# A change to a kernel

A Trainium2 kernel in raw Bass. Each change is traced through the code before it is run; then its result is given, and at the end why.

## The inputs

From the reference program:

~~~python
D_MODEL = 1024
BATCH = 1
SEQ = 256
DEPTH = 1
CONV_DIM = 512
CONV_WIDTH = 31
GLA_HEADS = 4
GLA_DK = 128
GLA_DV = 256
GLA_LOWRANK = 16
GLA_TAU = 16.0
GLA_CHUNK = 64
QK_DIM = GLA_HEADS * GLA_DK
V_DIM = GLA_HEADS * GLA_DV
N_BRANCH = 2
N_GROUPS = 4
EXPERTS_PER_GROUP = 8
N_EXPERTS = N_GROUPS * EXPERTS_PER_GROUP
TOP_K = 2
D_EXPERT = 512
EPS = 1e-6
N_MOD = 6
IN_SIZES = (2 * CONV_DIM, QK_DIM, QK_DIM, V_DIM, V_DIM, GLA_LOWRANK, N_BRANCH * D_MODEL)
IN_DIM = 2 * CONV_DIM + 2 * QK_DIM + 2 * V_DIM + GLA_LOWRANK + N_BRANCH * D_MODEL
DEPTH_2 = 2
D_MIX = D_MODEL
HEAD_DIM = 64
RWKV_WIDTH = D_MIX // 2
RWKV_HEADS = RWKV_WIDTH // HEAD_DIM
MOBA_WIDTH = D_MIX - RWKV_WIDTH
MOBA_HEADS = MOBA_WIDTH // HEAD_DIM
DECAY_LORA = 64
ICLR_LORA = 64
GATE_LORA = 128
RWKV_PROJ = 3 * RWKV_WIDTH + DECAY_LORA + ICLR_LORA + GATE_LORA
MOBA_PROJ = 3 * MOBA_WIDTH
D_PROJ = RWKV_PROJ + MOBA_PROJ
LNX_EPS = 64e-5
MOBA_BLOCK = 256
MOBA_TOPK = 3
MOBA_Q_CHUNK = 16
MEM_LEN = 256
def setup_inputs(seed=0):
    out = dict(first_inputs(seed))
    for name, value in second_inputs(seed + 1).items():
        if name != "x":
            out[name + "_2"] = value
    return out
def setup_inputs(seed=0):
    import zlib
    import numpy as np
    out = dict(_drawn_inputs(seed))
    spreads = {}
    factors = {'g_norm1': 3.083,
     'b_dw': 6.805,
     'g_conv_ln': 5.958,
     'b_conv_ln': 8.0,
     'b_conv_pw': 8.0,
     'b_a2': 8.0,
     'g_gla_norm': 5.902,
     'b_router_g': 8.0,
     'b_router_e': 8.0,
     'final_norm_g_2': 2.861,
     'ffn1_norm_g_2': 4.603,
     'mix_norm_g_2': 3.033,
     'rwkv_a0_2': 3.18,
     'rwkv_k_k_2': 4.798,
     'rwkv_k_a_2': 3.936,
     'rwkv_ln_g_2': 5.639,
     'rwkv_ln_b_2': 6.058,
     'xattn_norm_g_2': 8.0,
     'mem_norm_g_2': 8.0,
     'ffn2_norm_g_2': 5.871}
    for name, (base, spread) in spreads.items():
        noise = np.random.default_rng([zlib.crc32(name.encode()), seed]).standard_normal(out[name].shape)
        drawn = base * np.exp(spread * noise) if base else spread * noise
        out[name] = jnp.asarray(drawn.astype(out[name].dtype))
    for name, factor in factors.items():
        out[name] = (out[name] * factor).astype(out[name].dtype)
    return out
~~~

## The kernel

This version passes the check below. Parts that the changes do not touch are left out, as marked.

~~~python
import concourse.bass as bass
from concourse import mybir
import itertools
from contextlib import ExitStack
import numpy as np
F32 = mybir.dt.float32
ALU = mybir.AluOpType
ACT = mybir.ActivationFunctionType
AX = mybir.AxisListType
P = 128
SEQ = 256
D = 1024
KD = D // P
NT = SEQ // P
# ... lines 15 to 19 left out
GH, GDK, GDV, LOWRANK, TAU = 4, 128, 256, 16, 16.0
# ... lines 21 to 23 left out
HD = 64
NH = 8
RB = 32
XH, XHD = 4, 256
# ... lines 28 to 31 left out
EYE = 0
ONES = 1
LEV = 2
UPPER = 9
UPPER_EQ = 10
# ... lines 37 to 70 left out
NDIST = 3 * P
# ... lines 72 to 107 left out
PAIRS = NE // 2
PIECES = 12
HALF = SLOT // 2
UP_MOE, DOWN_MOE = 4 * PAIRS, 2 * PAIRS
def build(nc, a, out):
    ctx = ExitStack()
    with ctx:
        def sem(name):
            return ctx.enter_context(nc.semaphore(name))
        def sb(name, shape, where=None):
            return (where or ctx).enter_context(nc.sbuf_tensor(name, [P] + shape, F32))
        bank = [ctx.enter_context(nc.psum_tensor(f"bank{n}", [P, 512], F32)) for n in range(8)]
        x = sb("x", [NT, D])
        xT = sb("xT", [KD, SEQ])
        xs = sb("xs", [NT, D])
        ring = sb("ring", [SLOTS, SLOT])
        K = sb("K", [NCONST, P])
# ... lines 125 to 128 left out
        rstd = sb("rstd", [8])
        eye = K[:, EYE, :]
# ... lines 131 to 136 left out
        r_psum = sem("r_psum")
        r_ready = sem("r_ready")
# ... lines 139 to 141 left out
        rstd_ready = sem("rstd_ready")
# ... lines 143 to 145 left out
        xT_act = sem("xT_act")
        xT_dve = sem("xT_dve")
# ... lines 148 to 154 left out
        def slot_w(s, k, n):
            return ring[:, s, 0:k * n].rearrange("p (k n) -> p k n", k=k)
        class Steps:
# ... lines 158 to 162 left out
            def sync(self, back=0):
                self.eng.wait_ge(self.s, self.base + self.n - back)
            def loop(self, count, per, start=0):
                outer = self.base + self.n
                with self.eng.Fori(0, count) as i:
                    self.base, self.n = outer + i * per, 0
                    yield i
                    assert self.n == per, (self.n, per)
                self.base, self.n = outer + count * per, 0
# ... lines 172 to 181 left out
        def norm_sums(act, n):
            row_sums()
            act.wait_ge(rstd_ready, n + 1)
            nc.scalar.activation(strided(xs[:, 0, :], n), by_chunk(x[:, 0, :], n), ACT.Copy,
                                 scale=rstd[:, 0:1]).then_inc(xs_act, 1)
# ... lines 187 to 221 left out
        XT_BLOCK1, XT_NORM = 3, 4
# ... lines 223 to 232 left out
        def chunk_ready(pe, l, j, k):
            s, i = {0: (xT_act, 2), 1: (xT_act, 2), 2: (xT_dve, 1), 3: (xT_dve, 2),
                    4: (xT_act, 3), 5: (xT_act, 4), 6: (xT_dve, 3), 7: (xT_dve, 4)}[k]
            pe.wait_ge(s, l * (4 * XT_NORM) + (XT_BLOCK1 + XT_NORM * j + i))
        def spread_rstd(pe, e, where):
            pe.wait_ge(rstd_ready, e + 1)
            for t in range(NT):
                last = nc.tensor.matmul(where[:, t * P:(t + 1) * P], rstd[:, t:t + 1].to_broadcast([P, P]), eye,
                                        start=True, stop=True)
            last.then_inc(r_psum, 1)
# ... lines 243 to 270 left out
        AT = sb("AT", [3, GH * P], mix)
# ... lines 272 to 347 left out
        hid_up = sem("hid_up")
        hid_silu = sem("hid_silu")
        hid_h = sem("hid_h")
# ... lines 351 to 381 left out
        def taken(pe, g):
            if g in BY_DVE:
                pe.wait_ge(proj_dve, BY_DVE.index(g) + 1)
            else:
                pe.wait_ge(proj_act, BY_ACT.index(g) + 1)
        ph2 = ExitStack()
        lc = sb("lc", [NC2], ph2)
        gap = sb("gap", [168], ph2)
        memT = sb("memT", [KD, SEQ], ph2)
# ... lines 391 to 398 stand in the diff
        lw = sb("lw", [4, SEQ], mix2)
        cw = sb("cw", [4, SEQ], mix2)
        aT = sb("aT", [4, SEQ], mix2)
# ... lines 402 to 450 left out
        bias_dram = nc.dram_tensor("bias_by_distance", (NH, P, NDIST), F32)
        up_full = {s: sem(f"up_full{s}") for s in (1, 3)}
# ... lines 453 to 460 left out
        shifted = sem("shifted")
        lo_ready = sem("lo_ready")
        lora_psum = sem("lora_psum")
# ... lines 464 to 469 stand in the diff
        rk_ready = sem("rk_ready")
        dec2_ready = sem("dec2_ready")
        e_ready = sem("e_ready")
# ... lines 473 to 512 left out
        def wait_piece(eng, j, base=(0,) * SLOTS, turn=0):
# ... lines 514 to 531 left out
        def sync1(sp):
# ... lines 533 to 559 left out
            def expert_piece(e2, p):
                m, half, e = p // 4, (p // 2) % 2, p % 2
                if m < 2:
                    src = a[("w1", "w3")[m]][0, e2 + e].rearrange("(p k) n -> p k n", p=P)
                    sp.dma_start(up_rows(p), src[:, 4 * half:4 * half + 4, :]).then_inc(moe_full[p // 2], 16)
                else:
                    src = a["w2"][0, e2 + e].rearrange("(p k) n -> p k n", p=P)
# ... lines 567 to 1165 left out
            def up(n):
                pe.wait_ge(xg_act, n + 1)
                pe.wait_ge(xg_dve, n + 1)
                for m in range(2):
                    if m == 1:
                        pe.wait_ge(whotT_ready, n + 1)
                    for half in range(2):
                        pe.wait_ge(moe_full[2 * m + half], n * 32 + 32)
                        for k in range(4):
                            for e in range(2):
                                last = nc.tensor.matmul(bank[2 + m][e * CAP:(e + 1) * CAP, :],
                                                        xg[:, 4 * half + k, e * CAP:(e + 1) * CAP],
                                                        up_rows(4 * m + 2 * half + e)[:, k, :],
                                                        start=(half == 0 and k == 0), stop=(half == 1 and k == 3))
                        last.then_inc(hid_up, 1)
# ... lines 1181 to 1198 left out
            def down(n):
                pe.wait_ge(hT_ready, n + 1)
                pe.wait_ge(xg_act, n + 2)
                pe.wait_ge(xg_dve, n + 2)
                for c in range(4):
                    if c % 2 == 0:
                        pe.wait_ge(moe_full[4 + c // 2], n * 32 + 32)
                    for half in range(2):
                        for e in range(2):
                            last = nc.tensor.matmul(bank[half][e * CAP:(e + 1) * CAP, :],
                                                    hTg[:, c * P + e * CAP:c * P + (e + 1) * CAP],
                                                    down_rows(8 + 2 * (c // 2) + e)[:, c % 2,
                                                                                    half * 512:(half + 1) * 512],
                                                    start=(c == 0), stop=(c == 3))
                    if c % 2 == 1:
                        last.then_inc(hid_down, 1)
# ... lines 1215 to 1231 left out
        def tensor_dense(pe):
            with pe.Fori(0, PAIRS) as n:
                def up(g):
                    e, hh = g // 2, g % 2
                    if g >= 2:
                        pe.wait_ge(h_ready, n * 4 + (g - 1))
                    for m in range(2):
                        for half in range(2):
                            pe.wait_ge(moe_full[2 * m + half], n * 32 + 32)
                        for c in range(2):
                            for k in range(KD):
                                w = up_rows(4 * m + 2 * (k // 4) + e)[:, k % 4, :].rearrange("p (q c) -> p c q", c=4)
                                last = nc.tensor.matmul(bank[2 * (g % 2) + m][:, c * SEQ:(c + 1) * SEQ],
                                                        w[:, 2 * hh + c, :], xT[:, k, :],
                                                        start=(k == 0), stop=(k == KD - 1))
                                if g == 3 and (m, c, k) in ((0, 1, 7), (1, 0, 0), (1, 1, 4)):
                                    last.then_inc(hid_up, 1)
                    last.then_inc(dense_up, 1)
                def down(e):
                    pe.wait_ge(h_ready, n * 4 + (2 * e + 2))
                    pe.wait_ge(moe_taken, n * 2 + (e + 1))
                    for half in range(2):
                        pe.wait_ge(moe_full[4 + half], n * 32 + 32)
                    for t in range(NT):
                        for half in range(2):
                            for c in range(4):
                                f = (c % 2) * SEQ + t * P
                                last = nc.tensor.matmul(bank[4 + 2 * t + half][:, :], hT[:, 2 * e + c // 2, f:f + P],
                                                        down_rows(8 + 2 * (c // 2) + e)[:, c % 2,
                                                                                        half * 512:(half + 1) * 512],
                                                        start=(c == 0), stop=(c == 3))
                                if (e, t, half, c) == (0, 0, 0, 0):
                                    last.then_inc(hid_up, 1)
                                if (e, t, half, c) == (1, 1, 1, 2):
                                    last.then_inc(hid_down, 1)
                    last.then_inc(hid_down if e else dense_down, 1)
# ... lines 1268 to 1294 left out
        def scalar_gathered(act):
            def gathered(n):
                act.wait_ge(xg_psum, n * 2 + 1)
                for k in range(4):
                    last = nc.scalar.activation(xg[:, k, :], bank[0][:, k * P:(k + 1) * P], ACT.Identity,
                                                scale=mcol[:, 3, k:k + 1], bias=mcol[:, 2, k:k + 1])
# ... lines 1301 to 1317 left out
        def vector_moe(dve, st):
# ... lines 1319 to 1342 left out
            prod = rt[:, :, 96:128]
# ... lines 1344 to 1415 left out
        def vector_gathered(dve):
# ... lines 1417 to 1447 left out
            for i in st.loop(PAIRS // 2, 4):
                for q in range(2):
# ... lines 1450 to 1453 left out
                    dve.wait_ge(hid_up, n * 4 + 4)
# ... lines 1455 to 1467 left out
        def vector_dense(dve, st):
            for n in st.loop(PAIRS, 6):
                def hidden(g):
                    dve.wait_ge(moe_silu, n * 4 + g + 1)
                    nc.vector.tensor_tensor(hT[:, g, :], sg[:, g % 2, :], bank[2 * (g % 2) + 1][:, :],
                                            ALU.mult).then_inc(h_ready, 1)
                def take(e):
# ... lines 1475 to 1479 left out
                    for t in range(NT):
                        for half in range(2):
                            cs = slice(half * 512, (half + 1) * 512)
                            ins = nc.vector.scalar_tensor_tensor(
# ... lines 1484 to 1486 left out
                            if (t, half) == (1, 1):
                                ins.then_inc(moe_taken, 1)
                            else:
                                st(ins)
                for g in range(4):
                    hidden(g)
# ... lines 1493 to 1499 left out
        J_FFN1, J_MIX, J_KV, J_MIXOUT, J_XQ, J_XO, J_FFN2 = 0, 22, 30, 35, 37, 39, 42
# ... lines 1501 to 1503 left out
        def slot_of(j):
            return (1 + j) % SLOTS
        def uses_before(j):
            return sum(1 for i in range(j) if i not in J_SKIPPED and slot_of(i) == slot_of(j))
        LAYER_USES = [sum(1 for j in range(PER_LAYER) if j not in J_SKIPPED and slot_of(j) == s)
                      for s in range(SLOTS)]
        MP, MP_DVE, MP_ACT = 13, 11, 2
        N_HEADS, N_LORA = 8, 8
# ... lines 1512 to 1517 stand in the diff
                ("B", 1, "R", 1), ("K", 1, "R", 1)]
        MAT_BANK = [2, 3, 6, 3, 6, 6, 4, 6, 4, 4, 4, 6, 4, 6]
        MAT_POS = [0, 2, 1, 3, 9, 11, 4, 5, 10, 12, 6, 7, 8, 13]
# ... lines 1521 to 1523 left out
        def mats_by_dve(idx):
            return 2 * (0, 2, 1, 3, 10, 11, 12, 8, 9, 13).index(idx) + 2
        def mat_bank(idx, e):
            return bank[MAT_BANK[idx] + (0 if idx in (1, 3) else e)]
        def mat_done(l, idx, e):
# ... lines 1529 to 1534 stand in the diff
            return s
        def heads4(t):
            return t.rearrange("p (h t) -> p h t", t=P)
        def sync2(sp):
            def load(s, src, k, n):
                sp.dma_start(slot_w(s, k, n), src).then_inc(w_full[s], 16)
            def ffn_piece(l, name, g, p, s):
                if p == 0:
                    w = a[name + "_w_in_2"][l].rearrange("(k p) n -> p k n", p=P)
                    dst = slot_w(s, KD, 512)
                    sp.dma_start(dst[:, :, 0:256], w[:, :, bass.ds(g * 256, 256)]).then_inc(w_full[s], 16)
                    sp.dma_start(dst[:, :, 256:512], w[:, :, bass.ds(g * 256 + D_FF, 256)]).then_inc(up_full[s], 16)
# ... lines 1547 to 1549 left out
            def ffn(l, n):
                f = l * 2 + n
                name = ("ffn1", "ffn2")[n]
                j0 = (J_FFN1, J_FFN2)[n]
# ... lines 1554 to 1559 left out
                with sp.Fori(0, 4) as i:
                    for p in range(SLOTS):
                        if p % 2 == 0:
                            sp.wait_ge(hid_up, f * FB + i * 2 + (UP_MOE + p // 2 + 1))
                        else:
                            sp.wait_ge(hid_down, f * FB + i * 2 + (DOWN_MOE + p // 2 + 1))
                        sp.sem_inc(sp_passed, 1)
                        ffn_piece(l, name, i * 2 + (2 + p // 2), p % 2, slot_of(j0 + p))
                for p in range(2):
                    if p == 0:
                        sp.wait_ge(hid_up, f * FB + (UP_MOE + 9))
                    else:
                        sp.wait_ge(hid_down, f * FB + (DOWN_MOE + 9))
                    sp.sem_inc(sp_passed, 1)
                    ffn_piece(l, name, 10, p, slot_of(j0 + p))
            def before_layer(l, p):
                if p == 0:
                    sp.wait_ge(hid_up, l * (2 * FB) + UP_MOE)
                    sp.sem_inc(sp_passed, 1)
                elif p == 1:
                    sp.wait_ge(hid_down, l * (2 * FB) + (DOWN_MOE - 1))
                    sp.sem_inc(sp_passed, 1)
                elif p == 3:
                    sp.wait_ge(hid_down, l * (2 * FB) + DOWN_MOE)
                    sp.sem_inc(sp_passed, 1)
            def read(l, j):
                if j in J_SKIPPED:
                    j -= SLOTS
                if j < J_MIX:
                    if j % 2 == 0:
                        sp.wait_ge(hid_up, l * (2 * FB) + (UP_MOE + j // 2 + 1))
                    else:
                        sp.wait_ge(hid_down, l * (2 * FB) + (DOWN_MOE + j // 2 + 1))
# ... lines 1593 to 1621 left out
        def pool2(pool):
            norm_rstd(pool, N_FINAL)
            pool.wait_ge(x_ready, 3)
            src = bass.AP(bias_dram, P - 1, [[NDIST - 1, P], [P * NDIST, NH], [1, SEQ]])
            pool.dma_start(biasT[:, :, :], src).then_inc(bias_loaded, 16)
            for l in range(DEPTH_2):
                norm_rstd(pool, l * 4 + 4)
                pool.wait_ge(lc_loaded, (l + 1) * 64)
                pool.wait_ge(xT_act, l * (4 * XT_NORM) + (XT_BLOCK1 + XT_NORM))
                pool.wait_ge(xT_dve, l * (4 * XT_NORM) + (XT_BLOCK1 + XT_NORM))
# ... lines 1632 to 1651 left out
                pool.wait_ge(xT_act, l * (4 * XT_NORM) + (XT_BLOCK1 + 4 * XT_NORM))
                pool.wait_ge(xT_dve, l * (4 * XT_NORM) + (XT_BLOCK1 + 4 * XT_NORM))
# ... lines 1654 to 1659 left out
            pool.dma_start(gf2_row[:, :], a["final_norm_g_2"].partition_broadcast(P)).then_inc(mem_loaded, 16)
            norm_rstd(pool, 12)
            pool.wait_ge(lc_loaded, DEPTH_2 * 64)
        def tensor2(pe):
# ... lines 1664 to 1717 stand in the diff
                if m < 11:
                    s = wait_piece2(pe, J_MIX + m // 2, l)
                    w = slot_w(s, KD, 512)
                    for c in range(2):
                        col = (m % 2) * 256 + c * P
                        for k in range(KD):
                            if (m, c) == (0, 0):
                                chunk_ready(pe, l, 1, k)
                            last = nc.tensor.matmul(b[:, c * SEQ:(c + 1) * SEQ], w[:, k, col:col + P], xT[:, k, :],
                                                    start=(k == 0), stop=(k == KD - 1))
                else:
                    t = m - 11
                    for part in range(2):
                        s = wait_piece2(pe, J_MIX + 5 + part, l)
                        w = slot_w(s, KD, 512)[:, :, 256:512] if part == 0 else slot_w(s, KD, 256)
                        for k in range(KD):
                            last = nc.tensor.matmul(b[:, part * 256:(part + 1) * 256], xT[:, k, t * P:(t + 1) * P],
                                                    w[:, k, :], start=(k == 0), stop=(k == KD - 1))
                last.then_inc(proj_full, 1)
                if m == 0:
                    spread_rstd(pe, l * 4 + 5, bank[7])
# ... lines 1739 to 1795 left out
            def mats(l, idx, es=(0, 1)):
# ... lines 1797 to 1814 left out
                lhs, lc_, rhs, rc_ = MATS[idx]
# ... lines 1816 to 1833 left out
            def moba_attention(l):
# ... lines 1835 to 1842 left out
                def turned(h):
                    pe.wait_ge(at_p, l * N_AT + (h + 1))
                    if h >= 2:
                        pe.wait_ge(at_tc, l * N_AT + (h - 1))
                    b = bank[6 + h % 2]
                    for c, (dst, src) in enumerate(((0, 0), (P, P), (2 * P, 2 * P))):
                        last = nc.tensor.transpose(b[:, dst:dst + P], sm[:, h % 2, src:src + P], eye)
                    last.then_inc(at_t, 1)
# ... lines 1851 to 1882 left out
            def rwkv_heads(l):
# ... lines 1884 to 1913 left out
                first, cross_, second = slice(0, P), slice(P, 2 * P), slice(2 * P, 3 * P)
# ... lines 1915 to 2013 left out
            def cross_attention(l):
# ... lines 2015 to 2037 left out
                def turned(h):
                    pe.wait_ge(at_p, l * N_AT + (NH + h + 1))
                    if h >= 2:
                        pe.wait_ge(at_tc, l * N_AT + (NH + h - 1))
                    for t in range(NT):
                        for m in range(2):
                            last = nc.tensor.transpose(bank[6 + h % 2][:, m * SEQ + t * P:m * SEQ + (t + 1) * P],
                                                       sx[:, h % 2, t * SEQ + m * P:t * SEQ + (m + 1) * P], eye)
                    last.then_inc(at_t, 1)
# ... lines 2047 to 2063 left out
                to_tokens(l, xT, J_XO, out_psum, 4)
            for l in range(DEPTH_2):
                raw_transposes(pe, l * 4 + 4)
                ffn(l, 0)
# ... lines 2068 to 2078 left out
                ffn(l, 1)
        def scalar2(act, st):
            def ffn(l, n):
                f = l * 2 + n
                gain = column(lc, C2, ("ffn1_g", "ffn2_g")[n])
# ... lines 2084 to 2103 stand in the diff
                                            scale=column(lc, C2, "k_k")[:, k:k + 1]))
                st.sync()
                nc.scalar.activation(flat(cw[:, :, :]), flat(kk[:, :, :]), ACT.Square).then_inc(kk_sq, 1)
                act.wait_ge(shifted, l * 7 + 7)
                nc.scalar.activation(pT[0:64, 12, :], pT[0:64, 12, :], ACT.Tanh).then_inc(lo_ready, 1)
                nc.scalar.activation(pT[:, 13, :], pT[:, 13, :], ACT.Sigmoid).then_inc(lo_ready, 1)
                for m in range(11, 13):
                    act.wait_ge(proj_full, l * MP + (G_N + m + 1))
                    nc.scalar.activation(vm[:, m - 11, :], bank[m % 8][:, :], ACT.Copy,
                                         scale=rstd[:, m - 11:m - 10]).then_inc(proj_act, 1)
# ... lines 2114 to 2120 left out
                    for n in range(2):
                        t = flat(bon[:, 2 * n:2 * n + 2, :])
                        nc.scalar.activation(t, t, ACT.Exp, scale=-0.5).then_inc(kk_rs, 1)
# ... lines 2124 to 2135 left out
                for t in range(NT):
                    act.wait_ge(lora_psum, l * N_LORA + (t + 7))
                    nc.scalar.activation(vt[:, t, :], bank[6 + t][:, :], ACT.Copy).then_inc(lora_act, 1)
                act.wait_ge(dec2_ready, l + 1)
                nc.scalar.activation(E3, E1, ACT.Exp, scale=KAPPA).then_inc(e_ready, 1)
                act.wait_ge(e_ready, l * 4 + 1)
                nc.scalar.activation(E1, E1, ACT.Exp, scale=-KAPPA).then_inc(e_ready, 1)
                nc.scalar.activation(flat(lw[:, :, :]), flat(lw[:, :, :]), ACT.Exp, scale=-KAPPA).then_inc(e_ready, 1)
                nc.scalar.activation(small[:, 0:4], small[:, 0:4], ACT.Exp, scale=-KAPPA).then_inc(e_ready, 1)
# ... lines 2145 to 2152 left out
                def take_kv(g):
                    act.wait_ge(kv_psum, l * 8 + (g + 1))
                    dst = flat(k_out[:, 2 * g:2 * g + 2, :]) if g < 4 else v_out[:, g % 2, (g // 2 - 2) * 512:
                                                                                 (g // 2 - 1) * 512]
                    nc.scalar.activation(dst, bank[g % 2][:, :], ACT.Copy).then_inc(kv_act, 1)
# ... lines 2158 to 2161 left out
                for h in range(NH):
# ... lines 2163 to 2167 left out
                    nc.scalar.activation(pmT[:, h % 2, :], bank[6 + h % 2][:, 0:384], ACT.Copy).then_inc(at_tc, 1)
# ... lines 2169 to 2175 left out
                for idx in (6, 7, 4, 5):
# ... lines 2177 to 2179 left out
                    for e in range(2):
                        act.wait_ge(mat_full, mat_done(l, idx, e))
                        dst = four(Noff, e) if idx == 4 else four((Luk, Mrb, Mrk)[idx - 5], e)[:, :, P:2 * P]
# ... lines 2183 to 2197 left out
                for n in range(2):
                    act.wait_ge(yy_psum, l * 2 + n + 1)
                    nc.scalar.activation(flat(xT[:, 2 * n:2 * n + 2, :]), bank[n][:, :], ACT.Copy).then_inc(yy_taken, 1)
# ... lines 2201 to 2204 left out
                for n in range(2):
                    act.wait_ge(heads_psum, l * N_HEADS + (n + 7))
                    st(nc.scalar.activation(xs[:, 1, n * 512:(n + 1) * 512], bank[2 + n][:, :], ACT.Ln,
                                            scale=1.0 / HD, bias=lnx_eps[:, 0:1]))
                st.sync()
                for n in range(2):
                    t = xs[:, 1, n * 512:(n + 1) * 512]
                    nc.scalar.activation(t, t, ACT.Exp, scale=-0.5).then_inc(gn_rs, 1)
                for k in range(4):
                    act.wait_ge(gn_norm, l * 2 + (k // 2 + 1))
                    last = nc.scalar.activation(xT[:, k, :], xT[:, k, :], ACT.Identity,
                                                scale=column(lc, C2, "ln_g")[:, k:k + 1],
# ... lines 2217 to 2219 left out
            def cross(l):
                gained_by_act(act, l * 4 + 6, column(lc, C2, "xattn_g"))
                for g in range(4):
                    act.wait_ge(xq_psum, l * 4 + (g + 1))
                    nc.scalar.activation(flat(qx[:, 2 * g:2 * g + 2, :]), bank[g][:, :], ACT.Copy,
                                         scale=XHD ** -0.5).then_inc(xq_act, 1)
                act.wait_ge(rstd_ready, l * 4 + 7)
# ... lines 2227 to 2237 left out
                def out(h):
                    act.wait_ge(at_o, l * N_AT + (NH + h + 1))
                    nc.scalar.activation(flat(xT[:, 2 * h:2 * h + 2, :]), bank[h][:, :], ACT.Copy).then_inc(xa_oc, 1)
                expo(0)
                for h in range(XH):
# ... lines 2243 to 2247 left out
                    nc.scalar.activation(pxT[:, h % 2, :], bank[6 + h % 2][:, :], ACT.Copy).then_inc(at_tc, 1)
# ... lines 2249 to 2251 left out
            for l in range(DEPTH_2):
                ffn(l, 0)
                mixer(l)
                cross(l)
                ffn(l, 1)
            act.wait_ge(x_ready, 11)
            row_sums()
        def vector2(dve, st):
            def ffn(l, n):
                f = l * 2 + n
                e = l * 4 + 4 + 3 * n
# ... lines 2263 to 2282 stand in the diff
                        dve.wait_ge(ffn_out, f + 1)
                    else:
                        dve.wait_ge(hid_down, f * FB + (DOWN_MOE + FB))
                    cs = slice(half * 512, (half + 1) * 512)
                    for t in range(NT):
                        last = nc.vector.scalar_tensor_tensor(out=x[:, t, cs], in0=bank[4 + 2 * half + t][:, :],
                                                              scalar=rstd[:, t:t + 1], in1=x[:, t, cs],
                                                              op0=ALU.mult, op1=ALU.add)
# ... lines 2291 to 2294 left out
            def spread():
                return R[:, :].unsqueeze(1).to_broadcast([P, 2, SEQ])
            def add_tokens(b0, done, count, e):
                for g in range(4):
                    half, t = g // 2, g % 2
                    cs = slice(half * 512, (half + 1) * 512)
                    dve.wait_ge(done, count + (g + 1))
                    last = nc.vector.tensor_tensor(x[:, t, cs], x[:, t, cs], bank[b0 + g][:, :], ALU.add)
# ... lines 2303 to 2306 left out
            def mixer(l):
                gained_by_dve(dve, l * 4 + 5, column(lc, C2, "mix_g"))
                def take(m, dst, scale=None):
                    dve.wait_ge(proj_full, l * MP + (G_N + m + 1))
                    two = bank[m % 8][:, :].rearrange("p (c t) -> p c t", c=2)
                    if scale is None:
                        ins = nc.vector.tensor_tensor(dst, two, spread(), ALU.mult)
                    else:
# ... lines 2315 to 2321 stand in the diff
                    p = pT[:, 2 * m:2 * m + 2, :]
                    d = bon[:, 2 * (m % 2):2 * (m % 2) + 2, :]
                    st(nc.vector.tensor_tensor(d[:, :, 1:SEQ], p[:, :, 0:SEQ - 1], p[:, :, 1:SEQ], ALU.subtract))
                    st(nc.vector.tensor_scalar(d[:, :, 0:1], p[:, :, 0:1], -1.0, None, ALU.mult))
                    st.sync()
                    for c in range(2):
                        last = nc.vector.scalar_tensor_tensor(
                            out=p[:, c, :], in0=d[:, c, :], scalar=column(lc, C2, "mu")[:, 2 * m + c:2 * m + c + 1],
                            in1=p[:, c, :], op0=ALU.mult, op1=ALU.add)
# ... lines 2331 to 2340 left out
                for m in range(4):
                    for ch in range(2):
                        cs = slice(ch * P, (ch + 1) * P)
# ... lines 2344 to 2355 left out
                nc.vector.tensor_tensor(flat(lw[:, :, :]), E1, flat(lw[:, :, :]), ALU.subtract).then_inc(dec2_ready, 1)
# ... lines 2357 to 2380 left out
                for m in range(4):
                    st(nc.vector.tensor_scalar(R2[:, m, :], pT[:, m, P:SEQ], small[:, m:m + 1], None, ALU.mult))
                    ins = nc.vector.tensor_scalar(KK2[:, m, :], kk[:, m, P:SEQ], small[:, m:m + 1], None, ALU.mult)
                    st(ins) if m < 3 else ins.then_inc(fac_ready, 1)
                def logits(h):
# ... lines 2386 to 2389 left out
                    nc.vector.tensor_tensor(sm[:, h % 2, P:384], b[:, P:384], biasT[:, h, :],
                                            ALU.add).then_inc(mb_sb, 1)
# ... lines 2392 to 2408 left out
                def diagonal(idx, e, dst, mask):
                    ch = idx // 2
                    src = heads4(mat_bank(idx, e)[:, :])
# ... lines 2412 to 2421 left out
                def masked(idx):
                    dst, at, mask = {8: (Luk, 0, UPPER), 9: (Luk, 2, UPPER), 10: (Mrb, 0, UPPER_EQ),
# ... lines 2424 to 2568 left out
def kernel(**inputs):
# ... lines 2570 to 2576 left out
    first = {"c": i["c"][0], "g_norm1": i["g_norm1"][0], "sh1": b_ada[0], "sc1": b_ada[1], "sh2": b_ada[3],
# ... lines 2578 to 2582 left out
    second = {"ffn1_g": "ffn1_norm_g_2", "mix_g": "mix_norm_g_2", "mu": "rwkv_mu_2", "w0": "rwkv_w0_2",
              "a0": "rwkv_a0_2", "k_k": "rwkv_k_k_2", "k_a": "rwkv_k_a_2", "r_k": "rwkv_r_k_2",
              "ln_g": "rwkv_ln_g_2", "ln_b": "rwkv_ln_b_2", "xattn_g": "xattn_norm_g_2",
              "mem_g": "mem_norm_g_2", "ffn2_g": "ffn2_norm_g_2"}
# ... lines 2587 to 2619 left out
~~~

## The check

Each version is built for the chip and then run in the instruction-level simulator with its race detector on. The run must end, and the outputs must be finite and agree with the reference within bounds. A version can fail by a data race, a semaphore race, a deadlock, NaN or inf, wrong values, a read of memory that it has not written, or a refusal by the build. The simulator fills memory that was never written with NaN and refuses most reads of bytes that still belong to an earlier tile.

## Change 1, to the kernel above

~~~diff
--- before.py
+++ after.py
@@ -391,8 +391,13 @@
         biasT = sb("biasT", [NH, SEQ], ph2)
         ffn = ExitStack()
         fh = sb("fh", [2, 512], ffn)
-        fs = sb("fs", [2, 512], ffn)
+        hh = sb("hh", [NT, SEQ], ffn)
+        fs = sb("fs", [NT, SEQ], ffn)
         gf2_row = sb("gf2_row", [D], ffn)
+        part = sb("part", [5, SEQ], ffn)
+        whole = sb("whole", [4, SEQ], ffn)
+        Sx = sb("Sx", [4, 4, P], ffn)
+        Tw = sb("Tw", [2, 4, 4, SEQ], ffn)
         ffn.close()
         mix2 = ExitStack()
         pT = sb("pT", [14, SEQ], mix2)
@@ -464,6 +469,8 @@
         lora_act = sem("lora_act")
         heads_psum = sem("heads_psum")
         hid_g = sem("hid_g")
+        ffn_prod = sem("ffn_prod")
+        ffn_copied = sem("ffn_copied")
         kk_sq = sem("kk_sq")
         kk_ss = sem("kk_ss")
         kk_rs = sem("kk_rs")
@@ -1512,6 +1519,25 @@
         N_AT = NH + XH
         KAPPA = float(np.exp(-0.5))
         FB = NGRP
+        N_PROD, N_COPIED, N_SUMS = 2 + 7 * (FB - 1), 1 + 3 * (FB - 1), 4 * (FB - 1)
+        def nth(f, per, first, each, g, k, i):
+            count = f * per + k if g < 2 else f * per + first + each * (g - 2) + k
+            return count if i is None else i * (2 * each) + count
+        def prod(f, g, name, i=None):
+            order = ("P1", "P2", "P6", "turned0", "P5", "P7", "P3", "turned") if g == 1 else (
+                "P1", "P2", "P6", "P5", "P7", "P3", "turned")
+            k = 1 if name == "first" else order.index(name) + (2 if g == 1 else 1)
+            return nth(f, N_PROD, 9, 7, g, k, i)
+        def copied(f, g, name, i=None):
+            order = ("P1", "h0", "P5", "h") if g == 1 else ("P1", "P5", "h")
+            return nth(f, N_COPIED, 4, 3, g, order.index(name) + 1, i)
+        def sums(f, g, name, i=None):
+            order = ("gate1", "P1+P6", "gate2", "weights")
+            k = 1 if g == 0 else order.index(name) + (2 if g == 1 else 1)
+            return nth(f, N_SUMS, 5, 4, g, k, i)
+        def per_piece(f, each, g, k, i=None):
+            count = (f * FB + g) * each + k
+            return count if i is None else i * (2 * each) + count
         MATS = [("KK", 0, "B", 0), ("B", 0, "KK", 0), ("KK", 1, "B", 1), ("B", 1, "KK", 1),
                 ("B", 0, "KK2", 0), ("K", 0, "KK2", 0), ("B", 0, "R2", 0), ("K", 0, "R2", 0),
                 ("K", 0, "KK", 0), ("K", 1, "KK", 1), ("B", 0, "R", 0), ("K", 0, "R", 0),
@@ -1529,6 +1555,9 @@
             return l * N_MAT + 2 * MAT_POS[idx] + e + 1
         def four(t, e):
             return t[:, 4 * e:4 * e + 4, :]
+        def up_count(l, n, g):
+            first = 0 if n == 0 else (FB // 2 if g % 2 == 0 else (FB + 1) // 2)
+            return l * FB + (first + g // 2 + 1)
         def wait_piece2(eng, j, l, turn=0):
             s = slot_of(j)
             eng.wait_ge(w_full[s], (l * LAYER_USES[s] + (U_BLOCK2[s] + uses_before(j) + 1) + turn) * 16)
@@ -1664,54 +1693,83 @@
             def ffn(l, n):
                 f = l * 2 + n
                 j0 = (J_FFN1, J_FFN2)[n]
-                def up(g, par, i=None):
+                def up_first():
+                    s = wait_piece2(pe, j0, l)
+                    w = slot_w(s, KD, 512)
+                    pe.wait_ge(up_full[s], up_count(l, n, 0) * 16)
+                    for t in range(NT):
+                        for k in range(KD):
+                            if t == 0:
+                                chunk_ready(pe, l, 3 * n, k)
+                            last = nc.tensor.matmul(bank[4 + t][:, :], xT[:, k, t * P:(t + 1) * P], w[:, k, :],
+                                                    start=(k == 0), stop=(k == KD - 1))
+                        last.then_inc((ffn_prod, hid_up)[t], 1)
+                def turned(g, i=None):
+                    pe.wait_ge(hid_h, per_piece(f, 1, g, 1, i))
+                    for c in range(2):
+                        for t in range(NT):
+                            last = nc.tensor.transpose(bank[3][:, c * SEQ + t * P:c * SEQ + (t + 1) * P],
+                                                       hh[:, t, c * P:(c + 1) * P], eye)
+                    last.then_inc(ffn_prod, 1)
+                def up(g, i=None):
                     turn = 0 if i is None else i
                     s = wait_piece2(pe, j0 + 2 * g, l, turn)
                     w = slot_w(s, KD, 512)
-                    first = 0 if n == 0 else (FB // 2 if par == 0 else (FB + 1) // 2)
-                    pe.wait_ge(up_full[s], (l * FB + (first + g // 2 + 1) + turn) * 16)
-                    for u in range(2):
-                        if g == 0 and u == 1:
-                            spread_rstd(pe, l * 4 + (4 + 3 * n), bank[4])
-                        for c in range(2):
-                            for k in range(KD):
-                                if g == 0 and (u, c) == (0, 0):
-                                    chunk_ready(pe, l, 3 * n, k)
-                                m = u * 256 + c * P
-                                last = nc.tensor.matmul(bank[2 * par + u][:, c * SEQ:(c + 1) * SEQ],
-                                                        w[:, k, m:m + P], xT[:, k, :],
-                                                        start=(k == 0), stop=(k == KD - 1))
-                    last.then_inc(hid_up, 1)
-                def down(g, par, i=None, start=False, stop=False):
+                    pe.wait_ge(up_full[s], (up_count(l, n, g) + turn) * 16)
+                    gate, linear = slice(0, SEQ), slice(SEQ, 2 * SEQ)
+                    first, second = slice(0, P), slice(P, SEQ)
+                    def product(b, lhs, rhs):
+                        for k in range(4):
+                            last = nc.tensor.matmul(bank[b][:, 0:SEQ], lhs(k), rhs(k), start=(k == 0), stop=(k == 3))
+                        return last
+                    def S(n_):
+                        return lambda k: Sx[:, n_ - 1, k, :]
+                    def T(n_):
+                        return lambda k: Tw[:, g % 2, n_ - 1, k, :]
+                    product(0, lambda k: xT[:, k, first], lambda k: w[:, k, gate]).then_inc(ffn_prod, 1)
+                    product(1, lambda k: xT[:, 4 + k, first], lambda k: w[:, 4 + k, gate]).then_inc(ffn_prod, 1)
+                    pe.wait_ge(hid_g, sums(f, g - 1, "weights", i))
+                    product(2, S(2), T(2)).then_inc(ffn_prod, 1)
+                    if g == 1:
+                        turned(0)
+                    pe.wait_ge(ffn_copied, copied(f, g, "P1", i))
+                    product(0, S(1), T(1)).then_inc(ffn_prod, 1)
+                    pe.wait_ge(hid_g, sums(f, g, "gate1", i))
+                    product(1, S(3), T(3)).then_inc(ffn_prod, 1)
+                    pe.wait_ge(hid_g, sums(f, g, "P1+P6", i))
+                    product(2, S(4), lambda k: w[:, 4 + k, linear]).then_inc(ffn_prod, 1)
+                    pe.wait_ge(ffn_copied, copied(f, g, "P5", i))
+                    product(0, lambda k: xT[:, 4 + k, second], T(4)).then_inc(hid_up, 1)
+                def down(g, i=None, start=False, stop=False):
                     turn = 0 if i is None else i
-                    count = f * FB + (g + 1) if i is None else f * FB + i * 2 + (g + 1)
-                    pe.wait_ge(hid_h, count)
+                    pe.wait_ge(ffn_copied, copied(f, max(g, 1), "h" if g else "h0", i))
                     s = wait_piece2(pe, j0 + 2 * g + 1, l, turn)
                     w = slot_w(s, 2, D)
                     for half in range(2):
+                        if half == 1 and g < FB - 1:
+                            turned(g + 1, i)
                         for t in range(NT):
                             for c in range(2):
                                 last = nc.tensor.matmul(bank[4 + 2 * half + t][:, :],
-                                                        fh[:, par, c * SEQ + t * P:c * SEQ + (t + 1) * P],
+                                                        fh[:, g % 2, c * SEQ + t * P:c * SEQ + (t + 1) * P],
                                                         w[:, c, half * 512:(half + 1) * 512],
                                                         start=(start and c == 0), stop=(stop and c == 1))
                         if stop and half == 0:
                             last.then_inc(ffn_out, 1)
                     last.then_inc(hid_down, 1)
-                up(0, 0)
-                up(1, 1)
-                down(0, 0, start=True)
+                up_first()
+                up(1)
+                down(0, start=True)
+                up(2)
+                down(1)
                 with pe.Fori(0, 4) as i:
-                    up(2, 0, i)
-                    down(1, 1, i)
-                    up(3, 1, i)
-                    down(2, 0, i)
-                up(10, 0)
-                down(9, 1)
-                down(10, 0, stop=True)
+                    for g in (3, 4):
+                        up(g, i)
+                        down(g - 1, i)
+                down(10, stop=True)
             def project(l, m):
                 if m == 7:
-                    pe.wait_ge(r_ready, l * 3 + 2)
+                    pe.wait_ge(r_ready, l + 1)
                 elif m >= 8:
                     pe.wait_ge(proj_dve, l * MP_DVE + (len(BY_DVE) + m - 7))
                 b = bank[m % 8]
@@ -2084,20 +2142,41 @@
                 if n == 0:
                     act.wait_ge(lc_loaded, (l + 1) * 64)
                 gained_by_act(act, l * 4 + (4 + 3 * n), gain)
-                take_spread(l, 2 * n, bank[4])
-                def silu(par, count):
-                    act.wait_ge(hid_g, count)
-                    nc.scalar.activation(fs[:, par, :], fs[:, par, :], ACT.Silu).then_inc(hid_silu, 1)
-                silu(0, f * FB + 1)
-                with act.Fori(0, FB // 2) as i:
-                    silu(1, f * FB + i * 2 + 2)
-                    silu(0, f * FB + i * 2 + 3)
-            def take_spread(l, nth, where):
-                act.wait_ge(r_psum, l * 3 + (nth + 1))
+                act.wait_ge(rstd_ready, l * 4 + (5 + 3 * n))
+                def copy(dst, src):
+                    nc.scalar.activation(dst, src, ACT.Copy).then_inc(ffn_copied, 1)
+                def silu(t, src):
+                    nc.scalar.activation(fs[:, t, :], src, ACT.Silu, scale=rstd[:, t:t + 1]).then_inc(hid_silu, 1)
+                def turned(g, i=None):
+                    act.wait_ge(ffn_prod, prod(f, max(g, 1), "turned" if g else "turned0", i))
+                    copy(fh[:, g % 2, :], bank[3][:, :])
+                def hidden(g, i=None):
+                    act.wait_ge(ffn_prod, prod(f, g, "P1", i))
+                    copy(part[:, 0, :], bank[0][:, 0:SEQ])
+                    if g == 1:
+                        turned(0)
+                    act.wait_ge(ffn_prod, prod(f, g, "P5", i))
+                    copy(part[:, 1, :], bank[0][:, 0:SEQ])
+                    act.wait_ge(hid_g, sums(f, g, "gate1", i))
+                    silu(0, whole[:, 0, :])
+                    act.wait_ge(hid_g, sums(f, g, "gate2", i))
+                    silu(1, whole[:, 3, :])
+                    turned(g, i)
+                act.wait_ge(ffn_prod, prod(f, 0, "first"))
+                silu(0, bank[4][:, 0:SEQ])
+                act.wait_ge(hid_up, UP_MOE + per_piece(f, 1, 0, 1))
+                silu(1, bank[5][:, 0:SEQ])
+                hidden(1)
+                hidden(2)
+                with act.Fori(0, 4) as i:
+                    hidden(3, i)
+                    hidden(4, i)
+            def take_spread(l, where):
+                act.wait_ge(r_psum, l + 1)
                 nc.scalar.activation(R[:, :], where[:, 0:SEQ], ACT.Copy).then_inc(r_ready, 1)
             def mixer(l):
                 gained_by_act(act, l * 4 + 5, column(lc, C2, "mix_g"))
-                take_spread(l, 1, bank[7])
+                take_spread(l, bank[7])
                 act.wait_ge(shifted, l * 7 + 4)
                 for k in range(4):
                     st(nc.scalar.activation(kk[:, k, :], pT[:, 4 + k, :], ACT.Copy,
@@ -2263,20 +2342,89 @@
                 if n == 0:
                     dve.wait_ge(lc_loaded, (l + 1) * 64)
                 gained_by_dve(dve, e, column(lc, C2, ("ffn1_g", "ffn2_g")[n]))
-                def hidden(par, count):
-                    dve.wait_ge(hid_up, f * FB + (UP_MOE + count) if isinstance(count, int) else count + UP_MOE)
-                    two = bank[2 * par][:, :].rearrange("p (c t) -> p c t", c=2)
-                    nc.vector.tensor_tensor(fs[:, par, :].rearrange("p (c t) -> p c t", c=2), two, spread(),
-                                            ALU.mult).then_inc(hid_g, 1)
-                    dve.wait_ge(hid_silu, f * FB + count if isinstance(count, int) else count)
-                    nc.vector.scalar_tensor_tensor(out=fh[:, par, :], in0=fs[:, par, :], scalar=0.5,
-                                                   in1=bank[2 * par + 1][:, :], op0=ALU.mult,
-                                                   op1=ALU.mult).then_inc(hid_h, 1)
-                dve.wait_ge(r_ready, l * 3 + (2 * n + 1))
-                hidden(0, 1)
-                with dve.Fori(0, FB // 2) as i:
-                    hidden(1, f * FB + i * 2 + 2)
-                    hidden(0, f * FB + i * 2 + 3)
+                dve.wait_ge(xT_act, l * (4 * XT_NORM) + (XT_BLOCK1 + XT_NORM * (3 * n + 1)))
+                dve.wait_ge(xT_dve, l * (4 * XT_NORM) + (XT_BLOCK1 + XT_NORM * (3 * n + 1)))
+                x11, x12, x21, x22 = (xT[:, 4 * b:4 * b + 4, t * P:(t + 1) * P] for t in range(NT) for b in range(2))
+                st(nc.vector.tensor_tensor(Sx[:, 0, :, :], x21, x22, ALU.add))
+                st(nc.vector.tensor_tensor(Sx[:, 2, :, :], x11, x21, ALU.subtract))
+                st.sync()
+                st(nc.vector.tensor_tensor(Sx[:, 1, :, :], Sx[:, 0, :, :], x11, ALU.subtract))
+                st.sync()
+                st(nc.vector.tensor_tensor(Sx[:, 3, :, :], x12, Sx[:, 1, :, :], ALU.subtract))
+                st.sync()
+                j0 = (J_FFN1, J_FFN2)[n]
+                def blocks_of(g):
+                    w = slot_w(slot_of(j0 + 2 * g), KD, 512)
+                    return (w[:, 4 * b:4 * b + 4, c * SEQ:(c + 1) * SEQ] for b in range(2) for c in range(2))
+                def combine_first(g, i=None):
+                    turn = 0 if i is None else i
+                    s = wait_piece2(dve, j0 + 2 * g, l, turn)
+                    dve.wait_ge(up_full[s], (up_count(l, n, g) + turn) * 16)
+                    w11, w12, w21, w22 = blocks_of(g)
+                    T = Tw[:, g % 2]
+                    st(nc.vector.tensor_tensor(T[:, 0], w12, w11, ALU.subtract))
+                def combine_second(g):
+                    w11, w12, w21, w22 = blocks_of(g)
+                    T = Tw[:, g % 2]
+                    st.sync()
+                    st(nc.vector.tensor_tensor(T[:, 1], w22, T[:, 0], ALU.subtract))
+                def combine_third(g):
+                    w11, w12, w21, w22 = blocks_of(g)
+                    st(nc.vector.tensor_tensor(Tw[:, g % 2, 2], w22, w12, ALU.subtract))
+                def combine_fourth(g):
+                    w11, w12, w21, w22 = blocks_of(g)
+                    T = Tw[:, g % 2]
+                    st.sync()
+                    nc.vector.tensor_tensor(T[:, 3], w21, T[:, 1], ALU.subtract).then_inc(hid_g, 1)
+                def hidden(g, i=None):
+                    P1, P5, U2, U3, V = (part[:, n_, :] for n_ in range(5))
+                    ps = [bank[b][:, 0:SEQ] for b in range(3)]
+                    def add(dst, a_, b_):
+                        return nc.vector.tensor_tensor(dst, a_, b_, ALU.add)
+                    dve.wait_ge(ffn_prod, prod(f, g, "P2", i))
+                    dve.wait_ge(ffn_copied, copied(f, g, "P1", i))
+                    add(whole[:, 0, :], ps[1], P1).then_inc(hid_g, 1)
+                    if g < FB - 1:
+                        combine_first(g + 1, i)
+                    dve.wait_ge(ffn_prod, prod(f, g, "P6", i))
+                    add(U2, ps[2], P1).then_inc(hid_g, 1)
+                    if g < FB - 1:
+                        combine_second(g + 1)
+                    dve.wait_ge(ffn_copied, copied(f, g, "P5", i))
+                    dve.wait_ge(hid_g, sums(f, g, "P1+P6", i))
+                    st(add(V, P5, U2))
+                    dve.wait_ge(ffn_prod, prod(f, g, "P7", i))
+                    st(add(U3, ps[1], U2))
+                    st.sync()
+                    st(add(whole[:, 2, :], P5, U3))
+                    dve.wait_ge(ffn_prod, prod(f, g, "P3", i))
+                    st(add(whole[:, 1, :], ps[2], V))
+                    if g < FB - 1:
+                        combine_third(g + 1)
+                    dve.wait_ge(hid_up, UP_MOE + per_piece(f, 1, g, 1, i))
+                    add(whole[:, 3, :], ps[0], U3).then_inc(hid_g, 1)
+                    st.sync()
+                    dve.wait_ge(hid_silu, per_piece(f, 2, g, 2, i))
+                    nc.vector.scalar_tensor_tensor(out=hh[:, :, :], in0=fs[:, :, :], scalar=0.5, in1=whole[:, 1:3, :],
+                                                   op0=ALU.mult, op1=ALU.mult).then_inc(hid_h, 1)
+                    if g < FB - 1:
+                        combine_fourth(g + 1)
+                combine_first(1)
+                combine_second(1)
+                combine_third(1)
+                combine_fourth(1)
+                for t in range(NT):
+                    dve.wait_ge(hid_silu, per_piece(f, 2, 0, t + 1))
+                    ins = nc.vector.scalar_tensor_tensor(out=hh[:, t, :], in0=fs[:, t, :], scalar=0.5,
+                                                         in1=bank[4 + t][:, SEQ:2 * SEQ], op0=ALU.mult, op1=ALU.mult)
+                    st(ins) if t == 0 else ins.then_inc(hid_h, 1)
+                hidden(1)
+                hidden(2)
+                for i in st.loop(3, 14):
+                    hidden(3, i)
+                    hidden(4, i)
+                hidden(9)
+                hidden(10)
                 dve.wait_ge(rstd_ready, e + 1)
                 for half in range(2):
                     if half == 0:
@@ -2315,7 +2463,7 @@
                         ins = nc.vector.scalar_tensor_tensor(out=dst, in0=two, scalar=scale, in1=spread(),
                                                              op0=ALU.mult, op1=ALU.mult)
                     ins.then_inc(proj_dve, 1)
-                dve.wait_ge(r_ready, l * 3 + 2)
+                dve.wait_ge(r_ready, l + 1)
                 for m in range(7):
                     take(m, pT[:, 2 * m:2 * m + 2, :])
                     dve.wait_ge(proj_dve, l * MP_DVE + (len(BY_DVE) + m + 1))
~~~

### Trace

1. Hunks in order.
 - Buffers: `fs` becomes [NT, SEQ]; `hh`, `part`, `whole`, `Sx`, `Tw` join the `ffn` stack.
 - Semaphores `ffn_prod`, `ffn_copied` are new.
 - Count helpers `prod`, `copied`, `sums`, `per_piece`, and `up_count`.
 - PE ffn: piece 0 goes to banks 4/5, later pieces use seven half-size products in banks 0-2, transposes use bank 3; `project` waits `r_ready` at l+1.
 - ACT ffn: PSUM copies and Silu with `scale=rstd`; `take_spread` once per layer.
 - DVE ffn: block sums, weight combinations, output sums; the mixer's `r_ready` wait changes.

2. Algebra. `x11..x22` are (token half, k half); `w11..w22` are (k half, gate/linear). S1=x21+x22, S2=S1-x11, S3=x11-x21, S4=x12-S2; T1=w12-w11, T2=w22-T1, T3=w22-w12, T4=w21-T2. `whole[0]`=P1+P2 (gate, t0). U2=P1+P6, U3=U2+P7. `whole[3]`=U3+P4: T4 has the opposite sign to the usual one, so plus is right. `whole[1]`=P5+U2+P3 and `whole[2]`=U3+P5 are the linear halves. The old code put rstd on the gate and deferred the linear factor to the final `scalar=rstd[:, t:t + 1]`; the new Silu scale does the same. Values agree up to fp32 rounding.

3. `ffn_prod`. The old schedule (pieces 0..10) gives FB=11. `up_first` gives 1; `up(1)` gives P1=2, P2=3, P6=4, turned0=5, P5=6, P7=7, P3=8; `turned(1)` in `down(0)` gives 9. Helper: index+2, so P1=2 and turned=9. `up(2)`: P1=10, turned=16; helper 9+1 and 9+7. Piece 10 through g=4, i=3: 9+14+7+42=72=N_PROD.

4. `ffn_copied`: ACT does P1=1, h0=2, P5=3, h=4, then three per piece; the end is 31. `hid_g`: `combine_fourth(1)`=1, piece 1 gives 2..5, piece 2 gives 6..9; piece 10 ends at gate2=5+32+3=40=N_SUMS, with no weights step. `up(3, i)` uses `sums(f, 2, "weights", i)`=9+8i, correct. `hid_silu` is 22 per ffn, `hid_h` 11, both formerly based at zero.

5. Loops. PE and ACT run i=0..3 over g=3,4, reaching 10. DVE runs `st.loop(3, 14)`, pieces 3..8, then `hidden(9)`, `hidden(10)`. Each looped hidden has st at combine_first, combine_second, V, U3, whole[2], whole[1], combine_third: 7, so 14 per trip, and the assert holds.

6. Do bank reuses wait? P5 over P1 in bank 0: `copied(f, g, "P1", i)`. P7 over P2 in bank 1: gate1. P3 over P6 in bank 2: "P1+P6". P4 over P5: copied P5. The next P1 over P4, which DVE reads: `turned(g)` inside `down(g-1)` waits `hid_h` of piece g, after all DVE reads. Bank 3: `down(g)` waits the ACT copy of h before `turned(g+1)`.

7. Banks 4/5: `down(0)` overwrites piece 0 there. It waits h0, which follows `turned(0)`, which waits `hid_h` 1, after ACT's Silu and DVE's reads. DVE reads bank 4 only after `hid_silu` 1, when ACT is at bank 5. Earlier occupants: chunk 0 needs the completed x columns of both token halves, which came from banks 4 and 5. `raw_transposes` is left out; waiting for count 2 on chunks 0 and 1 fits them sharing one bank, but the bank numbers are not printed.

8. Accumulation flags. The Trainium skill's PSUM page says `first_mm` clears bits over a bank and its quadrants. Each product is the only open group in its bank, and `turned` inside `down` touches bank 3 only, leaving the open sums in 4..7 alone.

9. SBUF reuse. `Tw[g%2]`: `combine_first(g+1)` follows the P2 wait of piece g, so `up(g-1)` has finished. `fh[g%2]`: `turned(g)` follows `down(g-2)` on PE; the TensorE page has matmuls complete in program order. `hh`: written after `hid_up` of g, past `turned(g-1)`. `part[0]` and `part[1]`: rewritten only after PE passes `hid_h` of the previous piece. `whole[0]`: DVE waited the Silus. `fs`: ACT waits the next gate1, later on DVE than the product that reads fs.

10. Same-engine reads on DVE. Does V see U2? `dve.wait_ge(hid_g, sums(f, g, "P1+P6", i))` closes it. U3 to whole[2], T1 to T2, T2 to T4 and the S chain each have `st.sync()`. The final product has a sync after whole[1] and whole[2].

11. Weight slots now have a DVE reader, while SP refills on `hid_up`. `hid_up` for g comes after PE's wait for weights(g), so after every DVE read. `up_count` gives the old sums: for n=1, even pieces start at FB//2=5, slot 3.

12. Deadlock? `combine_first(3)` in `hidden(2)` needs SP past p=1, hence `down(0)`, which PE issues before `up(2)`. `down(0)` needs h0 and `hid_h` 2, both earlier. In piece 1, ACT copies P1, then h0, then P5, while PE issues P1, turned0, P5. No cycle.

13. Operands: every DVE add has one PSUM input; outputs are fp32 in SBUF. Products are 128 by 256, legal.

14. Removed waits: `spread_rstd` now runs once per layer, and r_psum and r_ready become l+1 in all three printed uses. rstd is rewritten only after x is updated, after every Silu.

15. The `ffn` stack now holds 61 KiB and shares addresses with `mix2`. `gf2_row` keeps its 8 KiB offset. Lifetimes of `mix2` tensors beyond `aT`, and pool writes in left-out lines, cannot be checked; printed mixer work is ordered by x and xT.

16. No fault was found. The riskiest new accesses are P1 of the next piece into bank 0, closed by `pe.wait_ge(hid_h, per_piece(f, 1, g, 1, i))`, and the wider overlay, which the printed lines do not contradict. The forecast is a pass.

Verdict before the run: it passes the check (chance of passing: 77 in 100).

### Result

The version passed the check. It also gave the right result on a Trainium2 chip.

## Why change 1 passed

A near version failed with a data race:

~~~text
PsumBankConflict: PSUM bank conflict (core 0): DVE READ(bank0) and the earlier Activation READ(bank0) both use PSUM bank 0, partitions 0-31, and nothing orders them: the earlier instruction is Activation instruction #227 and engine DVE is only synchronized with Activation instructions through #225.
Prior Instruction I-6751 : ACT Activation wait:S[ffn_prod]>=6 out=[dt.float32@part_set+256:[[1280, 128], [1, 256]]] in=[dt.float32@bank0_set:[[512, 128], [1, 256]], 0, 1, 0] func=ActivationFunctionType.Copy  update:S[ffn_copied]++1
[cut]
~~~

From that version to this one (the hunks that bear on the fault; 3 others are left out):

~~~diff
--- before.py
+++ after.py
@@ -1740,5 +1740,4 @@
                     product(2, S(4), lambda k: w[:, 4 + k, linear]).then_inc(ffn_prod, 1)
                     pe.wait_ge(ffn_copied, copied(f, g, "P5", i))
-                    pe.wait_ge(hid_g, sums(f, g, "P1+P6+P5", i))
                     product(0, lambda k: xT[:, 4 + k, second], T(4)).then_inc(hid_up, 1)
                 def down(g, i=None, start=False, stop=False):
@@ -2392,14 +2391,12 @@
                     if g < FB - 1:
                         combine_second(g + 1)
-                    dve.wait_ge(ffn_prod, prod(f, g, "P5", i))
+                    dve.wait_ge(ffn_copied, copied(f, g, "P5", i))
                     dve.wait_ge(hid_g, sums(f, g, "P1+P6", i))
-                    add(V, ps[0], U2).then_inc(hid_g, 1)
+                    st(add(V, P5, U2))
                     dve.wait_ge(ffn_prod, prod(f, g, "P7", i))
                     st(add(U3, ps[1], U2))
                     st.sync()
-                    dve.wait_ge(ffn_copied, copied(f, g, "P5", i))
                     st(add(whole[:, 2, :], P5, U3))
                     dve.wait_ge(ffn_prod, prod(f, g, "P3", i))
-                    dve.wait_ge(hid_g, sums(f, g, "P1+P6+P5", i))
                     st(add(whole[:, 1, :], ps[2], V))
                     if g < FB - 1:
~~~

The PSUM page of the Trainium skill decides the case, and the message agrees: two engines may not touch one bank and quadrant at once, reads against reads included.

The weakest place is P5 in bank 0. ACT copies it by `copy(part[:, 1, :], bank[0][:, 0:SEQ])`. The near version's DVE waited for `prod(f, g, "P5", i)` and its own "P1+P6" sum, not for ACT's copy of P5, and then ran `add(V, ps[0], U2)`, so both readers were released by the same matmul. The message shows that pair's ACT side: a copy into `part` at offset 256, waiting `ffn_prod` 6. That is P5 of piece 1 with f=0 (index 4 plus 2). DVE knew Activation only through #225, likely the P1 copy, with the turned0 copy and P5's copy after it.

Now `dve.wait_ge(ffn_copied, copied(f, g, "P5", i))` comes first and `st(add(V, P5, U2))` reads the SBUF copy. DVE's only read of bank 0 left is P4, after `hid_up`. ACT's next read there is the next piece's P1, which PE writes only after the current piece's `hid_h`. PE's dropped wait on "P1+P6+P5" is no longer needed, because ACT alone reads P5 and PE still waits its copy before P4.

The trace in hindsight. The right forecast was reached without testing the decisive pair. Step 6 closes PE's reuse of banks 0 to 3, but no step asks whether ACT and DVE read P5 in bank 0 together; step 7 asks that only for banks 4 and 5. Step 10 names the P1+P6 wait for V, not the P5 copy wait.

Step 13 is false: "every DVE add has one PSUM input". V (P5+U2) and whole[2] (P5+U3) have none.

Step 7's "which came from banks 4 and 5" fails after the dense path: `bank[4 + 2 * t + half]` gives 4 and 6 for the first column half. Bank 5 is likely covered by the chunk 4 to 7 waits.

Steps 7, 14 and 15 lean partly on left-out lines; the pass settles their doubts for the simulated run.

To carry over. When a PSUM result gains a second reader on another engine, check that the two reads are ordered with each other as well as with the matmul, or that the second reads an SBUF copy after waiting for it.
